# A change to a kernel

A Trainium2 kernel in raw Bass. Each change is traced through the code before it is run; then its result is given, and at the end why.

## The inputs

From the reference program:

~~~python
D_MODEL = 1024
BATCH = 1
SEQ = 512
DEPTH = 2
N_A_LAYERS = DEPTH // 2
N_B_LAYERS = DEPTH - N_A_LAYERS
D_FF = ((8 * D_MODEL // 3 + 255) // 256) * 256
N_FFN_PER_LAYER = 2
POOL_WINDOWS = (2, 4, 8, 16)
POOL_GROUPS = len(POOL_WINDOWS)
POOL_GROUP_DIM = D_MODEL // POOL_GROUPS
ATTN_GROUPS = ((128, 1), (512, 4), (2048, 16))
N_ATTN_GROUPS = len(ATTN_GROUPS)
HEAD_DIM = 64
HEADS_PER_GROUP = D_MODEL // (2 * HEAD_DIM)
QKV_WIDTH = N_ATTN_GROUPS * HEADS_PER_GROUP * HEAD_DIM
O_WIDTH = HEADS_PER_GROUP * HEAD_DIM
ROPE_THETA = 10000.0
N_NORMS_PER_LAYER = 6
RMS_EPS = 1e-6
NEG_BIG = -1e30
CTX_LEN = 256
GRID_W = 64
N_MIXERS = 4
GROUP_W = D_MODEL // N_MIXERS
D_MIX = GROUP_W * N_MIXERS
HG_DK = 64
HG_DV = 64
HG_HEADS = GROUP_W // HG_DV
HG_CHUNK = 64
GA_HEADS = GROUP_W // HEAD_DIM
GA_KV = GA_HEADS // 2
DF_V = 64
DF_QK = DF_V // 2
DF_HEADS = GROUP_W // DF_V
WN_HEADS = GROUP_W // HEAD_DIM
WN_KV = WN_HEADS // 2
WINDOW = 128
Q_BLOCK = 128
LN_EPS = 1e-5
def setup_inputs(seed=0):
    out = dict(first_inputs(seed))
    for name, value in second_inputs(seed + 1).items():
        if name != "x":
            out[name + "_2"] = value
    return out
def setup_inputs(seed=0):
    import zlib
    import numpy as np
    out = dict(_drawn_inputs(seed))
    spreads = {}
    factors = {'ctx_2': 8.0,
     'c_ctx_2': 4.564,
     'b_ada_2': 7.286,
     'hg_lb_logits_2': 8.0,
     'hg_norm_g_2': 8.0,
     'ga_q_norm_g_2': 8.0,
     'ga_k_norm_g_2': 8.0,
     'df_lambda_2': 8.0,
     'df_subln_g_2': 8.0,
     'wn_sink_2': 8.0}
    for name, (base, spread) in spreads.items():
        noise = np.random.default_rng([zlib.crc32(name.encode()), seed]).standard_normal(out[name].shape)
        drawn = base * np.exp(spread * noise) if base else spread * noise
        out[name] = __import__('jax').numpy.asarray(drawn.astype(out[name].dtype))
    for name, factor in factors.items():
        out[name] = (out[name] * factor).astype(out[name].dtype)
    return out
~~~

## The kernel

This version passes the check below. Parts that the changes do not touch are left out, as marked.

~~~python
import math
from contextlib import ExitStack, nullcontext
import numpy as np
import concourse.bass as bass
from concourse import mybir
from concourse.alu_op_type import AluOpType as ALU
F32 = mybir.dt.float32
F32R = mybir.dt.float32r
BF16 = mybir.dt.bfloat16
I32 = mybir.dt.int32
ACT = mybir.ActivationFunctionType
AX = mybir.AxisListType
P = 128
D = 1024
KC = D // P
# ... lines 16 to 36 left out
FOUR = 4 * P
# ... lines 38 to 62 left out
def constants():
# ... lines 64 to 69 left out
    for d in range(P):
        first = (d // 32) % 2 == 0
        m[d + 32 if first else d - 32, d] = -1.0 if first else 1.0
# ... lines 73 to 77 left out
    for h in (16, 8):
# ... lines 79 to 83 left out
        first = ((p // h) % 2 == 0)[:, None]
        c[f"cos{h}"], c[f"sin{h}"] = np.cos(ang), np.where(first, -1.0, 1.0) * np.sin(ang)
# ... lines 86 to 100 left out
        (s >> (l + 1) == tt >> (l + 1)) & ((s >> l) % 2 == 0) & ((tt >> l) % 2 == 1) for l in range(NLOW - 1)]
    back = [s == tt] + [
        (s >> (l + 1) == tt >> (l + 1)) & ((s >> l) % 2 == 1) & ((tt >> l) % 2 == 0) for l in range(NLOW - 1)]
    levels = np.stack([np.stack(low, 1), np.stack(back, 1)], 1).reshape(P, -1).astype(np.float32)
# ... lines 105 to 113 stand in the diff
V_AT = (0, 0, 1, 0, 1, 1)
def tile_plan():
    plan = []
    def ffn(layer, i):
        f0 = 0
        for part in FF_PARTS:
            for j in range(part):
                plan.append(("cols", "ffn_w_gate", (layer, i), (f0 + j) * P))
                plan.append(("cols", "ffn_w_up", (layer, i), (f0 + j) * P))
            for m in range(KC):
                plan.append(("down", (layer, i), f0, part, m))
                if (layer, i) in ADA_FFNS and part != FF_PARTS[-1]:
                    n = sum(t[0] == "ada" for t in plan)
                    plan.append(("ada", n // 4, n % 4))
            f0 += part
    def pool():
        plan.extend(("cols", "pool_w_in", (0,), m * P) for m in range(KC))
        plan.extend(("group", g) for g in (0, 2))
        plan.extend(("cols", "pool_w_out", (0,), m * P) for m in range(KC))
    def attention():
        for hp in range(A_HEADS // 2):
            for g in range(3):
                plan.append(("cols", "attn_w_q", (0,), (g * 4 + hp) * P))
                plan.append(("cols", "w_k", (), (g * 4 + hp) * P))
                plan.append(("cols", "w_v", (), (g * 4 + hp) * P))
        plan.extend(("attn_o", m) for m in range(0, KC, 2))
    def mixers(layer):
        w = lambda c: plan.append(("cols", "w_in_2", (layer,), c * P))
        heads = lambda base, hp: plan.append(("heads", layer, base * P, hp))
# ... lines 143 to 145 left out
        for what, a in ATTEND_TILES:
            kind, hp = ATTENDS[a]
            if kind == "diff":
                w(dict(q=12, k=14, v=16, g=26)[what] + hp)
            elif what in "kv":
                w(dict(k=10, v=11)[what] + (10 if kind == "window" else 0))
            else:
                heads((8 if kind == "global" else 18) if what == "q" else (24 if kind == "global" else 28), hp)
        plan.extend(("mix_o", layer, m) for m in range(KC))
# ... lines 155 to 160 left out
    for layer in range(DEPTH):
# ... lines 162 to 165 left out
LOADED = [n for n, ada in enumerate(IS_ADA) if not ada]
NS = len(LOADED)
def even_runs(first, blocks):
    at = lambda b: [LOADED[first + 4 * b + j] for j in range(4)]
    b = 0
    while b < blocks:
        e, step = b + 1, None
        while e < blocks:
            d = {y - x for x, y in zip(at(e - 1), at(e))}
            if d not in ({4}, {8}) or (step is not None and d != {step}):
                break
            step = min(d)
            e += 1
        yield b, e - b, step or 4
# ... lines 180 to 182 left out
def lay_out_tiles(a):
    out = np.zeros((NT, P, KC, P), np.float32)
    for n, t in enumerate(tile_plan()):
        if t[0] == "cols":
            w = a[t[1]][t[2]][:, t[3]:t[3] + P]
        elif t[0] == "down":
            w = a["ffn_w_down"][t[1]][t[2] * P:(t[2] + t[3]) * P, t[4] * P:(t[4] + 1) * P]
        elif t[0] == "ada":
            layer, at = divmod(t[1] * FOUR, 3 * D)
            w = a["w_ada_2"][layer][t[2] * 2 * P:(t[2] + 1) * 2 * P, at:at + FOUR].reshape(2, P, 4, P).transpose(0, 2, 1, 3)
        elif t[0] == "heads":
            w = a["w_in_2"][t[1]][:, t[2]:t[2] + 2 * P].reshape(D, 4, HEAD)[:, [t[3], t[3] + 2]].reshape(D, P)
        elif t[0] == "mix_o":
            w = a["w_out_2"][t[1]][:, t[2] * P:(t[2] + 1) * P].reshape(4, 4, HEAD, P)
            w = np.stack([w[0], w[1][[0, 2, 1, 3]], w[2], w[3][[0, 2, 1, 3]]])
        elif t[0] == "group":
# ... lines 199 to 217 left out
def dilated_units():
    units = []
    for i in range(LQ):
        for h in range(2):
# ... lines 222 to 224 left out
            units.append((i, h, blocks))
    return units
def score_units(a, layer):
    kind, units = ATTENDS[a][0], []
    nq = NQ if layer < DEPTH - 1 else LQ
    heads = 2 if kind == "diff" else 1
    count = 2 * heads
    def unit(tiles, masks, h, of_ctx):
        if kind == "diff":
            lanes = [(HEAD * h + HEAD // 2 * m, HEAD // 2) for m in range(2)]
        else:
            lanes = [(HEAD * h_, HEAD) for h_ in range(2)]
        i = tiles[0][0]
        at = (i if not of_ctx or i >= LQ else nq + i) * count
        units.append(dict(tiles=tiles, masks=masks, lanes=lanes, n=tiles[0][3], h=2 * h, at=at, of_ctx=of_ctx, below=(nq + i) * count))
    for i in range(0, nq, 2):
        for h in range(heads):
            unit([(i + t, t * CTX, SEQ, CTX) for t in range(2)], [], h, True)
        for t in range(i, min(i + 2, LQ)):
            lo, hi = (max(t - 1, 0), min(t + 2, LQ)) if kind == "window" else (0, LQ)
            masks = [((j - lo) * P, "wprev" if j < t else "wnext") for j in range(lo, hi) if j != t and kind == "window"]
            for h in range(heads):
                unit([(t, 0, lo * P, (hi - lo) * P)], masks, h, False)
    return units
def value_groups(a, layer):
    kind, groups = ATTENDS[a][0], []
    for j in (LQ, LQ + 1):
        groups.append(dict(j=j, q0=0, n=SEQ, masks=[]))
    for j in range(LQ):
        lo, hi = (max(j - 1, 0), min(j + 2, LQ)) if kind == "window" else (0, LQ)
        masks = [((i - lo) * P, "wnext" if i > j else "wprev") for i in range(lo, hi) if i != j and kind == "window"]
        groups.append(dict(j=j, q0=lo * P, n=(hi - lo) * P, masks=masks))
    if layer < DEPTH - 1:
        for j in (LQ, LQ + 1):
            groups.append(dict(j=j, q0=SEQ, n=CTX, masks=[]))
    w = HEAD // 2 if kind == "diff" else HEAD
    out = [dict(g, m=m, lanes=[(HEAD * h + at, w, h) for h in range(2)]) for g in groups for m, at in enumerate(range(0, HEAD, w))]
    for i, g in enumerate(out):
        mine = [k for k, o in enumerate(out) if (o["q0"] == SEQ) == (g["q0"] == SEQ)]
# ... lines 264 to 340 stand in the diff
        self.n = {}
    def take(self, name, k=1):
        at = self.n.get(name, 0)
        self.n[name] = at + k
        return at
    def at(self, name):
        return self.n.get(name, 0)
# ... lines 348 to 352 left out
def build(nc, wts, par, con, tab, masks, levels, pos, x, ctx_in, out, scratch, stop=None):
    ctx = ExitStack()
    with ctx:
# ... lines 356 to 385 left out
        def mask(name):
            return mk[:, MASKS.index(name) * P:(MASKS.index(name) + 1) * P]
# ... lines 388 to 414 left out
        taken = sem("taken")
# ... lines 416 to 436 left out
        fv_ready, v_ready, aux_full, aux_done = sem("fv_ready"), sem("v_ready"), sem("aux_full"), sem("aux_done")
# ... lines 438 to 451 left out
        for layer in range(DEPTH):
            PHASES += [("ada", layer), ("scan", layer, 0), ("scan", layer, 1), ("attend", layer), ("mix", layer)]
        PHASES = PHASES[:stop]
        H_TOTAL = KC * (1 + sum(p[0] in ("ffn", "pool", "dilated", "mix") for p in PHASES))
# ... lines 456 to 464 left out
        LAST = len(ATTENDS) - 1
# ... lines 466 to 469 left out
        def fill_bank(fill):
            return 2 if fill in PROLOGUE and PROLOGUE.index(fill) % 2 else 4
        def lanes_of(a):
            return 4 if ATTENDS[a][0] == "diff" else 2
        def of_unit(v, a, u, at=None):
# ... lines 475 to 543 left out
        def halves(v, l):
# ... lines 545 to 558 left out
        def x_parts(layer=None):
# ... lines 560 to 594 left out
        def _(pool):
# ... lines 596 to 630 left out
            def low_parts(parts, ready):
                for src, hi, lo in parts:
                    pool.wait_ge(part_hi, c.take("part") + 1)
# ... lines 634 to 647 left out
        def _(act):
# ... lines 649 to 672 left out
            def loop_tiles(n0, blocks, after):
                for b, times, step in even_runs(n0 + 2, blocks):
                    with turns(act, times) as i:
                        for j in range(4):
# ... lines 677 to 679 left out
                            act.wait_ge(raw_in[at % RAW], i * (16 * step // RAW) + 16 * (at // RAW + 1))
# ... lines 681 to 700 left out
            def high_parts(parts):
                for src, hi, lo in parts:
                    act.wait_ge(part_ready, c.take("part") + 1)
                    act.activation(hi, src, ACT.Copy).then_inc(part_hi, 1)
            def h_squares():
                base = c.at("h")
# ... lines 707 to 711 left out
            def ffn(layer, i):
                h_squares()
                for part in FF_PARTS:
                    def silu(i, n, j):
                        if j % 2 == 0:
                            act.wait_ge(taken, i * 4 + (n + 1))
# ... lines 718 to 720 left out
                    if part != FF_PARTS[-1]:
                        tiles_loop(KC)
                exp_ln_tables()
                for m in range(KC):
                    tile()
                    if m:
                        act.wait_ge(taken, c.at("tile") - 1 + 4)
                        square(fo[:, m - 1, :])
                act.wait_ge(taken, c.at("tile") + 4)
# ... lines 730 to 743 left out
            def attend_dilated(scale):
                units = attention()
                q, k, v, p, pt, o = buffers()
                u0, g0 = c.at("unit"), c.at("group")
                ends = []
                for u in units:
                    ends.append(g0 + len(groups(u)) + (ends[-1] - g0 if ends else 0))
                def evacuate(i):
                    for b, blocks in enumerate(groups(units[i])):
# ... lines 753 to 760 left out
                for i, u in enumerate(units):
                    n = len(u["blocks"]) * P
                    act.wait_ge(neg_ready, u0 + i + 1)
                    if i >= len(p):
                        act.wait_ge(pt_full, ends[i - len(p)])
# ... lines 766 to 769 left out
                evacuate(len(units) - 1)
                c.take("unit", len(units))
            def dilated():
# ... lines 773 to 789 left out
                norm(taken, lambda k: n - 4 + k // 2 + 1 + 4, lambda k: fo[:, k, :])
# ... lines 791 to 802 left out
            def decays(s, t, way, layer):
# ... lines 804 to 808 left out
                last = t * P + (P - 1 if way == 0 else 0)
                act.activation(qi[s % 3], b, ACT.Exp)
                ins = act.activation(kd[s % 2], b, ACT.Exp, scale=-1.0, bias=sz[:, last:last + 1])
# ... lines 812 to 824 left out
            def scan(layer, hp):
                for j, what in enumerate("qgfif"):
                    n = tile()
                    if what in "qg":
                        v = (sq_q if what == "q" else sg)[:, 0:tokens(what, layer)]
                        act.wait_ge(taken, n + 1 + 4)
# ... lines 831 to 834 left out
                for way in range(2):
# ... lines 836 to 841 left out
                    for i in range(-1, NQ):
                        if i + 1 < NQ:
                            decays(s0 + i + 1, tiles_[i + 1], way, layer)
                        if i >= 0 and has_output(tiles_[i], layer):
# ... lines 846 to 849 left out
                            for rows, cols, l in far_products(way):
                                ins = act.activation(far[n % 2][rows, :, cols], ps[rows, 6:8, cols.start:cols.stop], ACT.Copy)
# ... lines 852 to 858 left out
            def head_rstd_of(fill, n_tok):
                act.wait_ge(aux_full, c.take("aux") + 1)
                b = banks(fill_bank(fill), n_tok)
                own(act.activation(b, b, ACT.Ln, bias=eps_c, scale=1.0 / HEAD))
                act.activation(b, b, ACT.Exp, scale=-0.5).then_inc(head_rstd, 1)
            def gate_silu(n_tok):
                act.wait_ge(gate_in, c.take("gate") + 1)
# ... lines 866 to 873 stand in the diff
                    n_tok = tokens(what, layer)
                    if what == "g":
                        gate_silu(n_tok)
                    elif ATTENDS[a][0] == "global" and what in "kq":
                        head_square(a, what, n_tok)
                def finish(fill):
                    what, a = fill
                    if what == "v":
                        c.take("aux")
                    elif ATTENDS[a][0] == "global" and what in "kq":
                        head_rstd_of(fill, tokens(what, layer))
                def exps(a, i):
                    u, scale = score_units(a, layer)[i], scale_of(ATTENDS[a][0])
                    act.wait_ge(negm_ready, c.take("scores") + 1)
                    m, d = of_unit(negm, a, u), of_unit(den2, a, u)
                    for t, (_, col_, _, n) in enumerate(u["tiles"]):
# ... lines 890 to 893 left out
                def rows(a):
                    n_i, n_l = out_tiles(layer), lanes_of(a)
                    act.wait_ge(scores_done, c.at("scores"))
                    if ATTENDS[a][0] == "window":
                        sunk = slice(LQ * n_l, (n_i + LQ) * n_l)
                        act.activation(esink[:, sunk], esink[:, sunk], ACT.Exp)
                    act.wait_ge(shrink_in, c.take("rows") + 1)
                    act.activation(shrink[:, 0:LQ * n_l], shrink[:, 0:LQ * n_l], ACT.Exp).then_inc(shrunk, 1)
                    act.wait_ge(den_given, c.at("rows"))
# ... lines 903 to 905 left out
                def weights(a, i):
                    g, scale = value_groups(a, layer)[i], scale_of(ATTENDS[a][0])
# ... lines 908 to 914 left out
                def end(a):
                    if ATTENDS[a][0] != "diff":
                        return
                    n_q = out_tiles(layer) * P
                    act.wait_ge(v_used, c.at("item"))
                    act.activation(osq[:, 0:n_q], banks(0, n_q), ACT.Square).then_inc(osq_ready, 1)
                    act.wait_ge(orms_full, c.take("orms") + 1)
# ... lines 922 to 928 stand in the diff
            def mix(layer):
                for m in range(KC):
                    tile()
                for k in range(KC):
# ... lines 933 to 951 left out
            run = dict(ffn=ffn, pool=pool, keep=keep, dilated=dilated, ada=ada_phase, scan=scan, attend=attend_phase, mix=mix)
# ... lines 953 to 955 left out
        def _(pe):
# ... lines 957 to 963 left out
            def mm3(outs, s, k, hi, lo, cols, start, stop):
                for w, x_, first, last in ((wh, hi, start, False), (wh, lo, False, False), (wl, hi, False, stop)):
                    for out_, at in zip(outs, cols):
                        ins = pe.matmul(out_, w[:, s, k * P:(k + 1) * P], x_(k, at), start=first, stop=last)
                return ins
            def settle():
                if c.at("tile"):
                    pe.wait_ge(taken, c.at("tile") + 4)
            def tiles_loop(n0, times, kn, hi, lo):
                with pe.Fori(0, times) as i:
                    for j in range(4):
                        pe.wait_ge(lo_done, i * 4 + (n0 + j + 1))
                        pe.wait_ge(taken, i * 4 + (n0 + j + 1))
# ... lines 977 to 979 left out
            def chunks(k, kn, hi, lo):
                tiles_loop(c.take("tile", k // 4 * 4), k // 4, kn, hi, lo)
                for j in range(k % 4):
                    n = tile()
                    pe.wait_ge(taken, n + 1)
# ... lines 985 to 991 left out
            def pair():
                n = tile()
                pe.wait_ge(taken, n + 3)
                return n, [2 * (n % 2), 2 * (n % 2) + 1]
            def down_and_ada(part):
                n0, g0 = c.take("tile", KC), c.take("ada group", KC // 4)
                with pe.Fori(0, KC // 4) as i:
                    for j in range(4):
                        n, at = n0 + j, LOADED[n0 + j] + 1
                        pe.wait_ge(lo_done, i * 4 + (n + 1))
                        pe.wait_ge(taken, i * 4 + (n + 1))
                        for k in range(part):
                            ins = mm3([ps[:, n % 4, 0:SEQ]], n % SPLIT, k, a_hi, a_lo, [0], k == 0, k == part - 1)
# ... lines 1005 to 1034 left out
            def first_two(tiles):
                n0, x0 = c.take("tile", 2), c.take("x", KC)
                pe.wait_ge(lo_done, n0 + 2)
                for k in range(KC):
                    pe.wait_ge(x_ready, x0 + k + 1)
                    for j, (bb, rr) in enumerate(tiles):
# ... lines 1041 to 1049 left out
            def ffn(layer, i):
# ... lines 1051 to 1053 left out
                for number, part in enumerate(FF_PARTS):
                    chunks(2 * part - (2 if number == 0 else 0), KC, x_hi, x_lo)
                    wait_a(part)
                    if part != FF_PARTS[-1]:
                        if has_ada(layer, i):
                            down_and_ada(part)
                        else:
                            chunks(KC, part, a_hi, a_lo)
                for m in range(KC):
                    n = tile()
                    pe.wait_ge(taken, n + 1)
                    for k in range(part):
                        ins = mm3([ps[:, n % 4, :]], n % SPLIT, k, a_hi, a_lo, [0], k == 0, k == part - 1)
# ... lines 1067 to 1092 left out
            def settle_but_this(n):
                pe.wait_ge(taken, n + 4)
            def attend_dilated():
                units = attention()
# ... lines 1097 to 1099 left out
                def scores(i):
                    u = units[i]
                    if i >= 2:
                        pe.wait_ge(p_ready, u0 + i - 1)
                    if i >= 1 and over(u) and over(units[i - 1]):
                        pe.wait_ge(p_ready, u0 + i)
                    for b, n in key_runs(i, u):
                        g, j, _ = u["blocks"][b]
                        masked = [a for a in range(b, b + n) if u["blocks"][a][2] is not None]
                        out_ = slot(i, u)[:, b * P:(b + n) * P]
                        ins = pe.matmul(out_, q(u, g), k(u, g, j, n), start=True, stop=not masked, skip_group_check=True)
                        for a in masked:
                            ins = pe.matmul(slot(i, u)[:, a * P:(a + 1) * P], mask("ident"), mask(u["blocks"][a][2]),
                                            start=False, stop=a == masked[-1], skip_group_check=True)
                    ins.then_inc(s_full, 1)
                def transposes(i):
                    u = units[i]
                    pe.wait_ge(p_ready, u0 + i + 1)
                    for b, blocks in enumerate(groups(u)):
# ... lines 1119 to 1124 left out
                        evacuated.append((name, c.at(name)))
                        for a, blk in enumerate(blocks):
                            ins = pe.transpose(ps[:, g % 2, a * P:(a + 1) * P], p[i % len(p)][:, blk * P:(blk + 1) * P], ident)
                        ins.then_inc(pt_full, 1)
                def values(i, last_group):
                    u = units[i]
# ... lines 1131 to 1135 left out
                    for b, (g, j, m) in enumerate(u["blocks"]):
                        ins = pe.matmul(o_psum, pt[i % 2][:, b * P:(b + 1) * P], v(u, g, j), start=b == 0, stop=b == n - 1)
                    ins.then_inc(o_full, 1)
                scores(0)
                ends = []
                for i in range(len(units)):
                    if i + 1 < len(units):
                        scores(i + 1)
                    transposes(i)
                    ends.append(len(evacuated))
                    if i >= 1:
                        values(i - 1, ends[i - 1])
                values(len(units) - 1, ends[-1])
                c.take("unit", len(units))
# ... lines 1150 to 1159 left out
            def dilated():
# ... lines 1161 to 1164 left out
                for hp in range(A_HEADS // 2):
                    settle()
                    for g in range(3):
                        for what in range(3):
                            n = tile()
                            pe.wait_ge(taken, n + 1)
# ... lines 1171 to 1176 left out
                            if what:
                                pe.wait_ge(taken, n + 4)
# ... lines 1179 to 1186 left out
                for m in range(0, KC, 2):
                    n, bb = pair()
                    for b in range(2):
                        for k in range(4):
                            blk = b * 4 + k
                            for w, x_, first, last in ((wh, ah, k == 0, False), (wh, al, False, False), (wl, ah, False, k == 3)):
                                ins = pe.matmul(ps[:, bb[b], :], w[:, n % SPLIT, blk * P:(blk + 1) * P],
                                                x_[:, (KC + k) * SEQ:(KC + k + 1) * SEQ], start=first, stop=last)
# ... lines 1195 to 1205 left out
            def products(s, t, way, full):
                pe.wait_ge(ops_ready, s + 1)
                if full:
# ... lines 1209 to 1223 left out
                    for h in range(2):
                        r = slice(HEAD * h, HEAD * (h + 1))
                        for rows, cols, l in far_products(way):
                            ins = pe.matmul(ps[rows, 6 + h, cols], level(s, l)[r, rows], level(s, l)[r, cols], start=True, stop=True)
# ... lines 1228 to 1231 left out
            def step(s, t, full):
# ... lines 1233 to 1245 left out
            def scan(layer, hp):
                if hp == 0:
                    settle()
                    n = c.at("tile")
                    first_two([([2 * ((n + j) % 2), 2 * ((n + j) % 2) + 1], runs(tokens(what, layer))) for j, what in enumerate("qg")])
                for j, what in enumerate("qgfif"):
# ... lines 1252 to 1256 left out
                for way in range(2):
# ... lines 1258 to 1260 left out
                    for i in range(-1, NQ):
                        if i + 1 < NQ:
                            products(s0 + i + 1, tiles_[i + 1], way, has_output(tiles_[i + 1], layer))
                        if i >= 0:
                            step(s0 + i, tiles_[i], has_output(tiles_[i], layer))
                get(d2p, "d2p")
                turn_outputs(so, out_tiles(layer), 6)
            def add_mask(lanes, name, last):
                for out_ in lanes:
# ... lines 1270 to 1284 stand in the diff
                    what, a = fill
                    at = fill_bank(fill) * 512
                    if what == "v":
                        pe.wait_ge(fv_ready, c.take("fv") + 1)
                        for i in range(NQ):
                            ins = pe.transpose(flat[:, at + i * P:at + (i + 1) * P], fv2[:, i * P:(i + 1) * P], ident)
                        c.take("aux")
                        ins.then_inc(aux_full, 1)
                    elif ATTENDS[a][0] == "global" and what in "kq":
# ... lines 1294 to 1296 left out
                        c.take("aux")
                        ins.then_inc(aux_full, 1)
                def scores(a, i):
                    (qh, ql), (kh, kl) = parts_of(Q_AT[a]), parts_of(K_AT[a])
                    u = score_units(a, layer)[i]
                    if i == 0:
                        c.take("parts", len(FIRST_TILES[a]))
                        pe.wait_ge(parts_ready, c.at("parts"))
                        pe.wait_ge(lrow_ready, c.at("rows"))
                        pe.wait_ge(o_free, c.at("ended"))
                        if a == 0:
                            pe.wait_ge(exp_done, c.at("item"))
                    pe.wait_ge(scores_done, c.take("scores"))
                    for q_tile, col_, tok, n in u["tiles"]:
                        for number, (x_, y_) in enumerate(((qh, kh), (qh, kl), (ql, kh))):
                            for lane, (r0, w) in enumerate(u["lanes"]):
                                ins = pe.matmul(ps[:, 6 + lane, col_:col_ + n], x_[r0:r0 + w, q_tile * P:(q_tile + 1) * P], y_[r0:r0 + w, tok:tok + n],
                                                start=number == 0 and col_ == 0, stop=number == 2 and not u["masks"], skip_group_check=True)
                    for number, (col_, name) in enumerate(u["masks"]):
                        ins = add_mask([ps[:, 6 + lane, col_:col_ + P] for lane in range(2)], name, number == len(u["masks"]) - 1)
                    ins.then_inc(scores_full, 1)
                def rows(a):
                    pe.wait_ge(lcol_ready, c.take("rows") + 1)
                    for i in range(out_tiles(layer)):
                        ins = pe.transpose(flat[:, 6 * 512 + i * P:6 * 512 + (i + 1) * P], lcol[:, i * P:(i + 1) * P], ident)
                    ins.then_inc(lt_full, 1)
                def weights(a, i):
                    (qh, ql), (kh, kl) = parts_of(Q_AT[a]), parts_of(K_AT[a])
                    g = value_groups(a, layer)[i]
                    if i == 0:
                        pe.wait_ge(lrow_ready, c.at("rows"))
                        c.take("v", sum(w == "v" for w, of in ATTEND_TILES if of == a))
                        pe.wait_ge(v_ready, c.at("v"))
                        pe.wait_ge(taken, c.at("attend base") + len(PROLOGUE) - 1 + 4)
                        pe.wait_ge(aux_done, c.at("aux"))
                        pe.wait_ge(exp_done, c.at("item"))
                    c.take("item", 2)
                    if i >= rounds(a):
                        pe.wait_ge(exp_done, c.at("item") - 2 * rounds(a))
                    outs = [ps[:, weight_bank(a, i, lane), 0:g["n"]] for lane in range(2)]
                    q = slice(g["q0"], g["q0"] + g["n"])
                    key = slice(g["j"] * P, (g["j"] + 1) * P)
                    for number, (x_, y_) in enumerate(((kh, qh), (kl, qh), (kh, ql), (None, None))):
                        for lane, (r0, w, h) in enumerate(g["lanes"]):
                            r = slice(r0, r0 + w)
                            stat, mov = (ones_r[r, :], lrow[r, q]) if x_ is None else (x_[r, key], y_[r, q])
                            ins = pe.matmul(outs[lane], stat, mov, start=number == 0, stop=number == 3 and not g["masks"], skip_group_check=True)
                            if number == 3 and not g["masks"]:
                                ins.then_inc(st_full, 1)
                    for number, (at_, name) in enumerate(g["masks"]):
                        ins = add_mask([o_[:, at_:at_ + P] for o_ in outs], name, number == len(g["masks"]) - 1)
                    if g["masks"]:
                        ins.then_inc(st_full, 2)
                def values(a, i):
                    g = value_groups(a, layer)[i]
                    if i == 0:
                        pe.wait_ge(o_free, c.at("ended"))
                    for lane, (r0, w, h) in enumerate(g["lanes"]):
                        t = c.take("value")
                        pe.wait_ge(exp_done, t + 1)
                        vv = (nlv if g["m"] else v2)[V_AT[a]][:, g["j"] * P + HEAD * h:g["j"] * P + HEAD * (h + 1)]
                        pe.matmul(flat[HEAD * h:HEAD * (h + 1), g["q0"]:g["q0"] + g["n"]], vv, pring[t % len(pring)][:, 0:g["n"]],
                                  start=g["first"], stop=g["last"], skip_group_check=True).then_inc(v_used, 1)
                def end(a):
                    c.take("ended")
                    if ATTENDS[a][0] == "diff":
                        pe.wait_ge(osq_ready, c.take("osq") + 1)
                        pe.wait_ge(lrow_ready, c.at("rows"))
                        for b, (at_, w) in enumerate(runs(out_tiles(layer) * P)):
# ... lines 1366 to 1372 stand in the diff
            def mix(layer):
                wait_a(KC)
                settle()
                n_tok = out_tiles(layer) * P
# ... lines 1377 to 1380 left out
                for k in range(KC):
                    get(d2p, "d2p")
                    for b, (at, w) in enumerate(runs(n_tok)):
                        ins = pe.matmul(ps[:, 4 + b, 0:w], ones, hc[:, k, at:at + w], start=k == 0, stop=k == KC - 1)
                give(ins, p2d, "p2d")
                for k in range(KC):
                    get(a2p, "a2p")
                    for b, (at, w) in enumerate(runs(n_tok)):
# ... lines 1389 to 1392 left out
            run = dict(ffn=ffn, pool=pool, keep=lambda: None, dilated=dilated, ada=lambda layer: None, scan=scan, attend=attend_phase, mix=mix)
# ... lines 1394 to 1396 left out
        def _(dve):
# ... lines 1398 to 1416 left out
            def took(ins, n):
                ins.then_inc(taken, 1)
                dve.wait_ge(taken, n + 5)
# ... lines 1420 to 1426 left out
            def to_parts(parts, ready, name, form):
                x0 = c.take(name, KC)
                for k, (t, hi, lo) in enumerate(parts):
# ... lines 1430 to 1445 left out
            def down_loop(first, with_ada=False):
                n0 = c.take("tile", KC)
                with dve.Fori(0, KC // 4) as i:
                    for j in range(4):
# ... lines 1450 to 1453 left out
                        if first:
                            dve.tensor_copy(dst, src).then_inc(taken, 1)
                        else:
                            dve.tensor_tensor(dst, dst, src, ALU.add).then_inc(taken, 1)
                    if with_ada:
                        g = c.at("ada group")
                        rows = ada_rows[:, bass.ds(i * FOUR + g % 4 * FOUR, FOUR)]
                        dve.wait_ge(ada_done, i * 4 + 4 * (g + 1))
                        dve.tensor_copy(rows, ps[0:2, 6, :]).then_inc(ada_taken, 1)
                if with_ada:
                    c.take("ada group", KC // 4)
                dve.wait_ge(taken, n0 + KC + 4)
            def ffn_phase(layer, i):
                x_from_h(norm_gain(layer, 4 * i))
                for number, part in enumerate(FF_PARTS):
                    n0 = c.take("tile", 2 * part)
                    s0, o0, a0 = c.take("sil", part), c.take("own", part), c.take("a", part)
                    with dve.Fori(0, part // 2) as it:
                        for j in range(2):
# ... lines 1473 to 1476 left out
                            dve.tensor_tensor(tt[:, j, :], sil[:, j, :], ps[:, (n0 + 2 * j + 1) % 4, :], ALU.mult).then_inc(taken, 2)
                            dve.wait_ge(taken, it * 4 + (n0 + 2 * j + 6))
# ... lines 1479 to 1481 left out
                    dve.wait_ge(a_ready, a0 + part)
                    if number < len(FF_PARTS) - 1:
                        down_loop(number == 0, has_ada(layer, i))
# ... lines 1485 to 1495 left out
            def pool():
                x_from_h(norm_gain(0, 2))
                own(dve.memset(pads[:, :, 0:PAD], 0.0))
                for m in range(KC):
# ... lines 1500 to 1502 left out
                    step, src = 1, 0
                    while step < w:
                        dst = 1 if src != 1 else 2
                        own(dve.tensor_tensor(pads[:, dst, PAD:], pads[:, src, PAD:], pads[:, src, PAD - step:PAD + SEQ - step], ALU.add))
                        src, step = dst, 2 * step
# ... lines 1508 to 1548 left out
            def attend_dilated(scale):
                units = attention()
# ... lines 1551 to 1588 left out
            def dilated():
# ... lines 1590 to 1593 left out
                for hp in range(A_HEADS // 2):
                    for g in range(3):
                        for what in range(3):
# ... lines 1597 to 1602 left out
                            if what:
                                get(p2d, "p2d")
                                last = qk1[:, 2 * g + what - 1, :]
# ... lines 1606 to 1617 left out
            def ada_phase(layer):
# ... lines 1619 to 1626 left out
                if layer == 0:
# ... lines 1628 to 1634 left out
                    for l in range(DEPTH):
                        for a in range(2):
                            one = col("dfl", (l * 4 + 2 * a) * 32, 32)
# ... lines 1638 to 1652 left out
            def finish(layer, gates, gain, chunk):
# ... lines 1654 to 1672 left out
            def operands(s, t, way, full):
                dve.wait_ge(decay_ready, s + 1)
                b = slice(t * P, (t + 1) * P)
                last = P - 1 if way == 0 else 0
                own(dve.tensor_copy(sd[:, s % 4:s % 4 + 1], qi[s % 3][:, last:last + 1]))
                if full:
                    dve.tensor_tensor(qi[s % 3], qi[s % 3], sq_q[:, b], ALU.mult)
                    for l in range(LEVELS):
                        w = halves(level(s, l), l)
                        k_, q_ = halves(sk[:, b], l)[way], halves(sq_q[:, b], l)[1 - way]
# ... lines 1683 to 1744 left out
            def scan(layer, hp):
                for j, (what, dst) in enumerate(zip("qgfif", (sq_q, sg, sz, so, sz2))):
# ... lines 1747 to 1772 left out
                finish(layer, sg, col("hgn", layer), hp)
            def fill_take(a, layer, what):
                kind, n_tok = ATTENDS[a][0], tokens(what, layer)
# ... lines 1776 to 1780 left out
                elif what == "g":
                    took(dve.tensor_copy(sg2[:, 0:n_tok], src), n)
                    dve.sem_inc(gate_in, 1)
                elif kind == "global":
# ... lines 1785 to 1794 left out
            def fill_end(a, layer, what):
                kind, n_tok = ATTENDS[a][0], tokens(what, layer)
                if what == "g":
                    return
                if what == "v":
                    dve.wait_ge(aux_full, c.take("aux") + 1)
                    v = v2[V_AT[a]]
                    own(dve.tensor_copy(v, banks(fill_bank((what, a)), TOK)))
                    dve.sem_inc(aux_done, 1)
                    if kind == "diff":
                        own(dve.tensor_scalar(nlv[V_AT[a]], v, lamc[:, layer:layer + 1], None, ALU.mult))
                    dve.sem_inc(v_ready, 1)
# ... lines 1807 to 1809 left out
                if kind == "global":
                    c.take("aux")
# ... lines 1812 to 1814 left out
                    dve.sem_inc(aux_done, 1)
# ... lines 1816 to 1820 left out
                own(dve.tensor_tensor(tbuf, tbuf, tb[:, z + SEQ:z + 2 * SEQ], ALU.mult))
                own(dve.tensor_tensor(ta, ta, tbuf, ALU.add))
                own(dve.tensor_copy(hi[:, 0:SEQ], ta))
                c.take("parts")
# ... lines 1825 to 1832 stand in the diff
                def scores(a, i):
                    kind, hp = ATTENDS[a]
                    u, scale = score_units(a, layer)[i], scale_of(kind)
                    dve.wait_ge(scores_full, c.take("scores") + 1)
                    n_t = len(u["tiles"])
                    both = ps[:, 6:8, 0:n_t * u["n"]].rearrange("p a (t n) -> p a t n", t=n_t)
                    m = of_unit(negm, a, u)
                    own(dve.tensor_reduce(m, both, AX.X, ALU.max))
                    if not u["of_ctx"]:
                        dve.wait_ge(negm_ready, c.at("scores") - 1)
                        ins = dve.scalar_tensor_tensor(m, m, -scale, of_unit(negm, a, u, u["below"]), ALU.mult, ALU.min)
                    elif kind == "window":
                        sinks = pr[:, PAR_AT["sink"] + layer * 4 + hp:PAR_AT["sink"] + layer * 4 + hp + 3:2]
                        sinks = sinks.unsqueeze(2).to_broadcast([P, 2, n_t])
                        own(dve.scalar_tensor_tensor(m, m, scale, sinks, ALU.mult, ALU.max))
                        own(dve.tensor_tensor(of_unit(esink, a, u), sinks, m, ALU.subtract))
                        ins = dve.tensor_scalar(m, m, -1.0, None, ALU.mult)
                    else:
                        ins = dve.tensor_scalar(m, m, -scale, None, ALU.mult)
                    ins.then_inc(negm_ready, 1)
                def rows(a):
                    kind, scale = ATTENDS[a][0], scale_of(ATTENDS[a][0])
                    n_i, n_l = out_tiles(layer), lanes_of(a)
                    near_, ctx_ = slice(0, LQ * n_l), slice(n_i * n_l, (n_i + LQ) * n_l)
                    dve.wait_ge(negm_ready, c.at("scores"))
# ... lines 1858 to 1860 left out
                    dve.wait_ge(shrunk, c.take("rows") + 1)
# ... lines 1862 to 1866 left out
                    dve.wait_ge(lnd_ready, c.at("rows"))
# ... lines 1868 to 1873 left out
                    of = lambda v: v.rearrange("p (i a) -> p i a", a=n_l)
                    dve.tensor_copy(to[:, :, :, 0], of(hcol[:, 0:cols].bitcast(F32)))
                    dve.tensor_tensor(to[:, :, :, 1], of(nr), of(hcol[:, 0:cols].bitcast(F32)), ALU.subtract).then_inc(lcol_ready, 1)
                def end(a):
                    kind, hp = ATTENDS[a]
                    n_q = out_tiles(layer) * P
                    dve.wait_ge(gate_ready, c.take("gate") + 1)
                    c.take("item", 2 * len(value_groups(a, layer)))
                    dve.wait_ge(v_used, c.at("item"))
                    t = sg2[:, 0:n_q]
                    if kind == "diff":
                        dve.wait_ge(orms_ready, c.take("orms") + 1)
                        own(dve.scalar_tensor_tensor(t, t, col("dfg", layer), banks(6, n_q), ALU.mult, ALU.mult))
                    own(dve.tensor_tensor(t, banks(0, n_q), t, ALU.mult))
# ... lines 1888 to 1894 stand in the diff
            def mix(layer):
                n = out_tiles(layer) * P
                for m in range(KC):
                    t = area((4 + m % 2) * TOK, TOK)
                    take_wide(t, n)
                    for s, (at, w) in enumerate(((0, SEQ), (SEQ, n - SEQ))):
# ... lines 1901 to 1927 left out
            dve.sem_inc(taken, 4)
            dve.sem_inc(h_ready, KC)
            c.take("h", KC)
            run = dict(ffn=ffn_phase, pool=pool, keep=lambda: None, dilated=dilated, ada=ada_phase, scan=scan, attend=attend_phase, mix=mix)
# ... lines 1932 to 1948 left out
def program(nc, arrays, stop=None):
    args = []
    for name in _PROGRAM_INPUTS:
        v = arrays[name]
        args.append(nc.dram_tensor(name + "_dram", v.shape, mybir.dt.from_np(v.dtype), kind="ExternalInput").ap())
# ... lines 1954 to 1964 left out
~~~

## The check

Each version is built for the chip and then run in the instruction-level simulator with its race detector on. The run must end, and the outputs must be finite and agree with the reference within bounds. A version can fail by a data race, a semaphore race, a deadlock, NaN or inf, wrong values, a read of memory that it has not written, or a refusal by the build. The simulator fills memory that was never written with NaN and refuses most reads of bytes that still belong to an earlier tile.

## Change 1, to the kernel above

~~~diff
--- before.py
+++ after.py
@@ -105,9 +105,9 @@
     return con, masks, levels
 ATTENDS = (("global", 0), ("global", 1), ("diff", 0), ("diff", 1), ("window", 0), ("window", 1))
 FIRST_TILES = ("kq", "q", "qk", "qk", "qk", "q")
-PROLOGUE = [("k", 0), ("q", 0), ("v", 0), ("q", 1), ("g", 0)]
-BESIDE = [[("q", 2), ("k", 2)], [("v", 2), ("g", 1), ("q", 3), ("k", 3)], [("v", 3), ("g", 2), ("q", 4), ("k", 4)],
-          [("v", 4), ("g", 3), ("q", 5)], [("g", 4)], [("g", 5)]]
+PROLOGUE = [("k", 0), ("q", 0), ("v", 0), ("q", 1), ("q", 2)]
+BESIDE = [[("k", 2), ("g", 0), ("v", 2)], [("g", 1), ("q", 3), ("k", 3), ("v", 3)], [("q", 4), ("g", 2), ("k", 4)],
+          [("q", 5), ("g", 3), ("v", 4)], [("g", 4)], [("g", 5)]]
 ATTEND_TILES = PROLOGUE + [t for f in BESIDE for t in f]
 Q_AT = (5, "e1", 4, 5, 6, "e0")
 K_AT = (6, 6, "e0", 7, "e1", "e1")
@@ -264,77 +264,78 @@
         g["first"], g["last"] = i == mine[0], i == mine[-1]
     return out
 def attend_steps(layer):
-    steps, late = [], []
-    def add(*step):
-        if step[0] == "scores":
-            flush()
-        steps.append(step)
-        if step[0] == "scores":
-            late.append(("exps", *step[1:]))
-        elif step[0] in ("half", "weights"):
-            flush()
-    def flush():
-        while late:
-            steps.append(late.pop())
-    units = [[("scores", a, u) for u in range(len(score_units(a, layer)))] for a in range(len(ATTENDS))]
-    def fill_steps(fills):
-        return [("half", f, part) for f in fills for part in range(2)]
-    def half(step):
-        add(*step)
-        if step[2] and step[1][0] != "g":
-            return [("finish", step[1])]
-        return []
-    ends = []
-    first = units[0][:]
-    for step in fill_steps(PROLOGUE):
-        ended = half(step)
-        for e in ends:
-            add(*e)
-        ends = ended
-        if PROLOGUE.index(step[1]) > 1 and first and (step[1][0], step[2]) != ("v", 0):
-            add(*first.pop(0))
-    halves = fill_steps(BESIDE[0])
-    for one in first:
-        add(*one)
-        if len(first) - first.index(one) == 1:
-            ends += half(halves.pop(0))
-    flush()
-    add("rows", 0)
-    ends += half(halves.pop(0))
+    steps, ends = [], []
+    def scores(a, u):
+        steps.extend([("scores", a, u), ("exps", a, u)])
+    def quarter(f, part):
+        steps.append(("quarter", f, part))
+        if part == 3 and f[0] != "g":
+            ends.append(("finish", f))
+    def finishes():
+        steps.extend(ends)
+        ends.clear()
+    quarters = lambda fills: [(f, part) for f in fills for part in range(4)]
+    units = [len(score_units(a, layer)) for a in range(len(ATTENDS))]
+    for f, part in quarters(PROLOGUE[:2]):
+        quarter(f, part)
+        if part == 1:
+            finishes()
+    done = 0
+    for number, (f, part) in enumerate(quarters(PROLOGUE[2:])):
+        quarter(f, part)
+        if part == 1:
+            finishes()
+        if number % 2 and number > 1 and done < units[0]:
+            scores(0, done)
+            done += 1
+    beside = quarters(BESIDE[0])
+    while done < units[0]:
+        scores(0, done)
+        finishes()
+        done += 1
+        if done < units[0]:
+            quarter(*beside.pop(0))
+            quarter(*beside.pop(0))
+    quarter(*beside.pop(0))
+    finishes()
+    quarter(*beside.pop(0))
+    finishes()
+    steps.append(("rows", 0))
+    quarter(*beside.pop(0))
+    finishes()
     for a in range(len(ATTENDS)):
-        last = a == len(ATTENDS) - 1
-        n = len(value_groups(a, layer))
+        n, last = len(value_groups(a, layer)), a == len(ATTENDS) - 1
         if a:
-            halves = fill_steps(BESIDE[a])
-        tail = halves.pop() if len(halves) > 1 else None
-        scores = [] if last else units[a + 1]
-        add("weights", a, 0)
+            beside = quarters(BESIDE[a])
+        tail = beside.pop()
+        m = 0 if last else units[a + 1]
+        due = [[u for u in range(m) if u * (n - 1) // m == i] for i in range(n)]
+        fill = [[q for j, q in enumerate(beside) if j * n // len(beside) == i] for i in range(n)]
         for i in range(n):
+            if i == 0:
+                steps.append(("weights", a, 0))
+            for u in due[i][:1]:
+                scores(a + 1, u)
             if i + 1 < n:
-                add("weights", a, i + 1)
-            for e in ends:
-                add(*e)
-            ends = []
-            mine = [s for u, s in enumerate(scores) if u * (n - 2) // len(scores) == i]
-            here = [s for j, s in enumerate(halves) if j * (n - 1) // len(halves) == i]
-            while mine or here:
-                if mine and (i or not here):
-                    add(*mine.pop(0))
-                if here:
-                    ends += half(here.pop(0))
+                steps.append(("weights", a, i + 1))
+            finishes()
+            before = len(fill[i]) // 2 if len(due[i]) > 1 else 0
+            for q in fill[i][:before]:
+                quarter(*q)
+            for u in due[i][1:]:
+                scores(a + 1, u)
             if i == n - 1 and not last:
-                flush()
-                for e in ends:
-                    add(*e)
-                ends = []
-                add("rows", a + 1)
-            add("values", a, i)
-        flush()
-        if tail:
-            ends += half(tail)
-        add("end", a)
-    for e in ends:
-        add(*e)
+                for q in fill[i]:
+                    quarter(*q)
+                finishes()
+                steps.append(("rows", a + 1))
+            steps.append(("values", a, i))
+            if i < n - 1 or last:
+                for q in fill[i][before:]:
+                    quarter(*q)
+        quarter(*tail)
+        steps.append(("end", a))
+    finishes()
     return steps
 class Tally:
     def __init__(self):
@@ -866,8 +867,8 @@
                 act.activation(sg2[:, 0:n_tok], sg2[:, 0:n_tok], ACT.Silu).then_inc(gate_ready, 1)
                 exp_ln_tables()
             def attend_phase(layer):
-                def half(fill, part):
-                    if part == 0:
+                def quarter(fill, part):
+                    if part < 3:
                         return
                     what, a = fill
                     tile()
@@ -922,7 +923,7 @@
                     b = banks(6, n_q)
                     own(act.activation(b, b, ACT.Ln, bias=eps_c, scale=1.0 / HEAD))
                     act.activation(b, b, ACT.Exp, scale=-0.5).then_inc(orms_ready, 1)
-                run_ = dict(half=half, finish=finish, exps=exps, rows=rows, weights=weights, end=end)
+                run_ = dict(quarter=quarter, finish=finish, exps=exps, rows=rows, weights=weights, end=end)
                 for step, *at in attend_steps(layer):
                     if step in run_:
                         run_[step](*at)
@@ -1270,15 +1271,15 @@
                     ins = pe.matmul(out_, mask("ident"), mask(name), start=False, stop=last, skip_group_check=True)
                 return ins
             def attend_phase(layer):
-                def half(fill, part):
+                def quarter(fill, part):
                     n, cols, bank = c.at("tile"), runs(tokens(fill[0], layer)), fill_bank(fill)
                     if part == 0:
                         pe.wait_ge(lo_done, n + 1)
                         pe.wait_ge(taken, n + (3 if fill in PROLOGUE else 4))
                         pe.wait_ge(aux_done, c.at("aux"))
-                    for k in range(part * KC // 2, (part + 1) * KC // 2):
+                    for k in range(part * KC // 4, (part + 1) * KC // 4):
                         ins = mm3([ps[:, bank + b, 0:w] for b, (_, w) in enumerate(cols)], n % SPLIT, k, m_hi, m_lo, cols, k == 0, k == KC - 1)
-                    if part:
+                    if part == 3:
                         ins.then_inc(tile_done, 1)
                         c.take("tile")
                 def finish(fill):
@@ -1366,7 +1367,7 @@
                             ins = pe.matmul(ps[:, 6 + b, 0:w], const("blk"), osq[:, at_:at_ + w], start=True, stop=True)
                         ins.then_inc(orms_full, 1)
                 c.n["attend base"] = c.at("tile")
-                run_ = dict(half=half, finish=finish, scores=scores, rows=rows, weights=weights, values=values, end=end)
+                run_ = dict(quarter=quarter, finish=finish, scores=scores, rows=rows, weights=weights, values=values, end=end)
                 for step, *at in attend_steps(layer):
                     if step in run_:
                         run_[step](*at)
@@ -1825,8 +1826,8 @@
                 dve.tensor_tensor(lo[:, 0:SEQ], ta, hi[:, 0:SEQ].bitcast(F32), ALU.subtract).then_inc(parts_ready, 1)
                 dve.wait_ge(parts_ready, c.at("parts"))
             def attend_phase(layer):
-                def half(fill, part):
-                    if part:
+                def quarter(fill, part):
+                    if part == 3:
                         fill_take(fill[1], layer, fill[0])
                 def finish(fill):
                     fill_end(fill[1], layer, fill[0])
@@ -1888,7 +1889,7 @@
                     dve.sem_inc(o_free, 1)
                     y = 2 * ["scan", "global", "diff", "window"].index(kind) + hp
                     split(t, ahk(y, TOK)[:, 0:n_q], alk(y, TOK)[:, 0:n_q], a_ready, "a")
-                run_ = dict(half=half, finish=finish, scores=scores, rows=rows, end=end)
+                run_ = dict(quarter=quarter, finish=finish, scores=scores, rows=rows, end=end)
                 for step, *at in attend_steps(layer):
                     if step in run_:
                         run_[step](*at)
~~~

### Trace

1. The diff in order.
 - `PROLOGUE`/`BESIDE`: q2 moves into the prologue (index 4, bank 4) and g0 into BESIDE[0]. The order in every later group up to 3 changes, touching tile order, banks 2..5, and semaphores `taken`, `aux_*`, `parts_ready`, `v_ready`, `gate_*`.
 - `attend_steps`: the step list is rebuilt. Halves become quarters, `exps` directly follows its `scores`, and the places of `finish`, `rows`, `values` and `end` change.
 - ACT: `half` becomes `quarter`, acting on part 3 only.
 - PE: `quarter` multiplies KC/4 = 2 chunks per part, with waits at part 0 and `tile_done` at part 3.
 - DVE: `quarter` calls `fill_take` at part 3 only.
 - Three `run_` dictionaries are renamed.

2. Quarter arithmetic. `range(part * KC // 4, (part + 1) * KC // 4)` with KC = 8 gives k = 0,1 / 2,3 / 4,5 / 6,7. `start` is k == 0 and `stop` is k == 7. `c.take("tile")` runs at part 3, so parts 0..3 share one n and one weight slot. ACT, PE and DVE each take the tile once. Closed.

3. Do slots of Q, K and V get overwritten while read?
 - q3 goes to slot 5 (q0) during a=1, after a=0 has ended. k3 goes to 7.
 - q4 goes to 6 (k0/k1) and k4 to "e1" (q1), both in or after a=2, when a=1 is done.
 - q5 goes to "e0" (k2) in a=3, after a=2.
 - v3 writes `v2[0]`, which a=1 reads. Its `finish` follows `("end", 1)`, where DVE runs `dve.wait_ge(v_used, c.at("item"))`.
 - v4 writes `v2[1]` after end(3), and a=2 had read it.

 No overlap appears in the printed lines.

4. Do the prologue banks collide? Indexes 0..4 give banks 4, 2, 4, 2, 4. finish(k0) uses bank 4 during q0 in bank 2. finish(q0) uses bank 2 during v0 in bank 4. finish(v0) uses bank 4 during q1 in bank 2. finish(q1) uses bank 2 during q2 in bank 4. A later part 0 waits `aux_done` for the earlier finishes and `taken` for the bank's previous tile. The beside fills all use bank 4; the only finishes there that write aux are the v ones, and each v is last in its group, so its finish comes before the next group's part 0. This closes too.

5. First scores, a=0, with NQ = 6 and LQ = 4 (CTX = 2P). Units are 3 + 3 + 1 = 7 when the layer is not the last. Prologue numbers 3, 5, 7, 9 and 11 place five of them. scores(0,0) comes after v0 part 3; finish(k0) came after q0 part 1 and finish(q0) after v0 part 1. The PE wait on `parts_ready` needs FIRST_TILES[0] = "kq", that is 2. It is met.

6. `parts_ready` for the other heads. Running totals of FIRST_TILES are 2, 3, 5, 7, 9, 10. Parts are finished in the order k0, q0, q1, q2, k2, q3, k3, q4, k4, q5, so the counts name the right tiles. The question is whether each finish precedes the first scores that needs it. In the new loop, `due[0]` always holds u = 0 (0 * (n-1) // m = 0). At i == 0 the list is: `("weights", a, 0)`, `scores(a + 1, 0)`, `("weights", a, 1)`, `finishes()`.
 - a=0: scores(1,0) needs q1, finished in the prologue. Good.
 - a=1: scores(2,0) needs k2. All four quarters of k2 run before `rows` 0 (two between the last scores, one plus one after), then `finishes()` is called. Good.
 - a=2: scores(3,0) needs q3 and k3. Beside of a=1 is g1, q3, k3, v3, with tail v3 part 3, so k3 is finished within a=1. Good.
 - a=3: scores(4,0) needs q4 and k4. BESIDE[2] is q4, g2, k4, and `tail = beside.pop()` is (k4, 3). The tail runs after the values loop and only appends ("finish", k4) to `ends`. Then ("end", 2), then a=3: weights(3,0), scores(4,0), exps(4,0), weights(3,1), and only then finish(k4).

7. Following that order on the engines. PE's scores(4,0) runs `c.take("parts", len(FIRST_TILES[a]))` and `pe.wait_ge(parts_ready, c.at("parts"))`, so it wants the 9th part. That increment is the `.then_inc(parts_ready, 1)` on `lo[:, 0:SEQ]`, at the close of `fill_end`, which DVE reaches through `finish(k4)`. DVE has scores(4,0) before it, starting with `dve.wait_ge(scores_full, c.take("scores") + 1)`. That increment comes from the same PE scores(4,0), after its `parts_ready` wait. PE waits for DVE and DVE for PE. The Trainium skill gives each engine its own instruction stream and joins the engines only through semaphores, so neither can step past its wait. In the removed code the loop emitted weights 0, weights 1, then `ends`, and only then `mine` scores, so k4 as tail was safe.

 Part of `fill_end` between the v branch and the rope lines is left out. Could a window k raise its part earlier? The printed increment sits in the common end of `fill_end`, and nothing printed raises it in `fill_take`.

8. A second case that does not rest on those left-out lines: v4. BESIDE[3] is q5, g3, v4, so the tail is (v4, 3) and finish(v4) is pending after end(3). For a=4 the list starts with weights(4,0), then scores(5,0), weights(4,1), and then `finishes()`. PE weights(4,0) at i == 0 takes one v for a = 4, making `c.at("v")` = 1 + 0 + 1 + 1 + 1 = 4 in the first layer, and runs `pe.wait_ge(v_ready, c.at("v"))`. The fourth `dve.sem_inc(v_ready, 1)` is in `fill_end` for v4, behind `dve.wait_ge(aux_full, ...)`, which PE's own finish(v4) raises further down its stream. PE therefore waits on something only its later instructions can start. The old BESIDE[3] began with v4 and ended with q5, so the v finish fell inside a=3.

 For comparison, v3 is pending at a=2 but needed at weights(3,0), after its finish; v2 is pending at a=1 and needed at weights(2,0). Those two hold.

9. Remaining places. Gates: g0 part 3 falls inside a=0 before end(0), g1..g3 fall inside their loops, and for g4 and g5 the tail is g part 3, placed before `end`, whose `gate_ready` wait it feeds through ACT's `gate_silu`. These hold. ACT's `exps` now directly follows `scores` in order; it waits `negm_ready` from DVE, which depends only on PE scores. That holds too.

10. Weighing. Slots, banks and counts traced clean up to a=2. The circular wait at scores(4,0) is met first, in the first attend phase, on every schedule, since it depends only on each engine's own program order. Were the left-out lines to spare it, the v4 wait at weights(4,0) stops PE by itself. The forecast is a deadlock, ahead of any output to compare.

Verdict before the run: it deadlocks (chance of passing: 3 in 100).

### Result

The version deadlocked.

~~~text
DeadlockException: Deadlock detected!
simulate(): machine quiescent with 22 timeline(s) still parked — deadlock:
  core 0 I-16257: parked on SemWait { wait: SyncWait { sync_type: semaphore, id: 155, ant_name: Some("parts_ready"), wait_mode: sem_ge_imm, wait_value: Some(9), wait_reg: None }, receive_overhead_ns: 12 }
  core 0 I-1742: parked on SemWait { wait: SyncWait { sync_type: semaphore, id: 106, ant_name: Some("hi_done"), wait_mode: sem_ge_reg, wait_value: None, wait_reg: Some("Pool_tmp_1739") }, receive_overhead_ns: 35 }
  core 0 I-25698: parked on SemWait { wait: SyncWait { sync_type: semaphore, id: 152, ant_name: Some("scores_full"), wait_mode: sem_ge_imm, wait_value: Some(43), wait_reg: None }, receive_overhead_ns: 7 }
[cut]
~~~

## Trying a fix

Steps 6 and 7 found it: PE's scores(4,0) wants `parts_ready` 9 while DVE wants `scores_full` 43, the first after 7+7+14+14 = 42. Draining `ends` after each `end` puts k4 first, also mends step 8's v4, and keeps v3 behind its bank's readers.

~~~diff
--- before.py
+++ after.py
@@ -336,5 +336,5 @@
         quarter(*tail)
         steps.append(("end", a))
-    finishes()
+        finishes()
     return steps
 class Tally:
~~~

Finishes of k4 and v4 now precede weights and scores of the next head on every engine. Each v finish still follows DVE's `v_used` wait in `end`, so `v2` is free, and `aux_done` is raised in DVE's next step. Counts and space stay the same. The main risk is a second fault behind this one, in left-out `weight_bank`, scratch areas or q2's earlier place in the prologue. Chance of passing: 82 in 100.

The patched version passed the check.

The run confirms that the patched list ends in the simulator; the patched version was not run on a chip. It cures both cycles, but no run tested v4's apart. It orders more than needed: v2 and v3 also finish before the next head's first weights. "Each v finish" is false: v0's runs in the prologue. "Counts ... stay the same" is false for the `aux_done` wait in `weights`, which at head 1 rises from 4 to 5. Ending `BESIDE[2]` with g2 was another place for k4.

## Why change 1 failed

A step that several engines walk may wait only for work that none of them reaches after a step depending on it. The rule comes from the code's program order plus the Trainium skill's separate instruction streams. Before the change the loop emitted `ends` before any `mine` scores, which protected a k left as tail, and `BESIDE[3]` began with v4. The skill's page on debugging hangs names unsatisfiable waits as a cause, so a chip would hang too (not run).

The trace in hindsight. The forecast and its cause were right, and steps 6 and 7 decided it. Step 6's four quarters of k2 before `rows` 0 hold for the first attend phase, where the run deadlocked; the last layer's six units leave two of them, parts 2 and 3, for after `rows` 0, though k2 is still finished within a=0.

The message settles step 7's doubt about the left-out lines of `fill_end` and `fill_take`: the ninth part did not come earlier. The value it gives for `scores_full` also agrees with step 10's first attend phase.

Step 8's second fault was never reached in the failing run. The patched version does not have it, since the finish of v4 now stands directly after `("end", 3)`, ahead of weights(4,0). Step 3 on slots rested on printed lines only; the patched version's pass agrees with it.

To carry over. When a change reorders a step list that several engines walk, list for each counted wait the step that raises it, and check that no engine must first pass a step depending on that wait, above all for work deferred past a loop's end.
